# Router stage: token loops rolled over tile pairs, two normalised-row buffers, statistics done in one pass

A Trainium2 kernel in raw Bass, reviewed for correctness before it was run.

## The reference

~~~python
import jax, jax.numpy as jnp
from jax import lax
import numpy as np
D_MODEL = 1024
BATCH = 1
SEQ = 1024
DEPTH = 1
PLE_DIM = 256
EPS = 1e-6
HG_HEADS = 4
HG_DK = 128
HG_DV = 128
HG_WIDTH = HG_HEADS * HG_DK
HG_CHUNK = 64
RET_HEADS = 4
RET_DK = 128
RET_DV = 256
RET_QK_WIDTH = RET_HEADS * RET_DK
RET_V_WIDTH = RET_HEADS * RET_DV
RET_CHUNK = 128
ROPE_BASE = 10000.0
IN_SPLITS = [HG_WIDTH, HG_WIDTH, HG_WIDTH, HG_WIDTH,
             RET_QK_WIDTH, RET_QK_WIDTH, RET_V_WIDTH, RET_V_WIDTH,
             D_MODEL, D_MODEL]
IN_TOTAL = sum(IN_SPLITS)
N_GROUPS = 4
EXPERTS_PER_GROUP = 8
N_EXPERTS = N_GROUPS * EXPERTS_PER_GROUP
TOP_K_IN_GROUP = 2
D_EXPERT = 256
kernel_name = 'hybrid_hgrn2_retention_hmoe_block'
def rmsnorm(x, g):
    xf = x.astype(jnp.float32)
    y = xf * lax.rsqrt(jnp.mean(xf * xf, axis=-1, keepdims=True) + EPS)
    return (y * g.astype(jnp.float32)).astype(x.dtype)
def _chunks(t, n_heads, chunk):
    b, s, w = t.shape
    return t.reshape(b, s // chunk, chunk, n_heads, w // n_heads).transpose(1, 0, 3, 2, 4)
def _unchunks(t):
    nc, b, h, c, d = t.shape
    return t.transpose(1, 0, 3, 2, 4).reshape(b, nc * c, h, d)
def hgrn2_lower_bound(lb_logits, layer):
    sm = jax.nn.softmax(lb_logits.astype(jnp.float32), axis=0)
    return jnp.cumsum(sm, axis=0)[layer]
def hgrn2_mix(q, f_logit, i, g, lb, norm_g):
    B, S, _ = q.shape
    C = HG_CHUNK
    qf = jax.nn.silu(q.astype(jnp.float32))
    z = f_logit.astype(jnp.float32)
    log_f = jnp.logaddexp(jnp.log(lb), jnp.log1p(-lb) + jax.nn.log_sigmoid(z))
    k = -jnp.expm1(log_f)
    qc = _chunks(qf, HG_HEADS, C)
    kc = _chunks(k, HG_HEADS, C)
    lc = _chunks(log_f, HG_HEADS, C)
    vc = _chunks(i.astype(jnp.float32), HG_HEADS, C)
    causal = jnp.tril(jnp.ones((C, C), dtype=bool))[:, :, None]
    def step(state, inp):
        q_, k_, lf, v_ = inp
        b = jnp.cumsum(lf, axis=2)
        diff = b[:, :, :, None, :] - b[:, :, None, :, :]
        decay = jnp.exp(jnp.where(causal, diff, -jnp.inf))
        scores = jnp.einsum('bhtk,bhsk,bhtsk->bhts', q_, k_, decay)
        o = (jnp.einsum('bhts,bhsv->bhtv', scores, v_)
             + jnp.einsum('bhtk,bhkv->bhtv', q_ * jnp.exp(b), state))
        b_last = b[:, :, -1, :]
        new_state = (jnp.exp(b_last)[..., None] * state
                     + jnp.einsum('bhsk,bhsv->bhkv', k_ * jnp.exp(b_last[:, :, None, :] - b), v_))
        return new_state, o
    s0 = jnp.zeros((B, HG_HEADS, HG_DK, HG_DV), jnp.float32)
    _, o = lax.scan(step, s0, (qc, kc, lc, vc))
    o = rmsnorm(_unchunks(o), norm_g).reshape(B, S, HG_HEADS * HG_DV)
    return (o * jax.nn.silu(g.astype(jnp.float32))).astype(q.dtype)
def rotary(t, pos):
    d = t.shape[-1]
    inv = ROPE_BASE ** (-jnp.arange(0, d, 2, dtype=jnp.float32) / d)
    ang = pos[:, None] * inv[None, :]
    cos = jnp.cos(ang)[None, :, None, :]
    sin = jnp.sin(ang)[None, :, None, :]
    t1, t2 = t[..., : d // 2], t[..., d // 2:]
    return jnp.concatenate([t1 * cos - t2 * sin, t1 * sin + t2 * cos], axis=-1)
def retention_mix(q, k, v, g, pos, norm_g):
    B, S, _ = q.shape
    C = RET_CHUNK
    qh = rotary(q.astype(jnp.float32).reshape(B, S, RET_HEADS, RET_DK), pos) * (RET_DK ** -0.5)
    kh = rotary(k.astype(jnp.float32).reshape(B, S, RET_HEADS, RET_DK), pos)
    qc = _chunks(qh.reshape(B, S, RET_QK_WIDTH), RET_HEADS, C)
    kc = _chunks(kh.reshape(B, S, RET_QK_WIDTH), RET_HEADS, C)
    vc = _chunks(v.astype(jnp.float32), RET_HEADS, C)
    lg = jnp.log1p(-jnp.exp2(-5.0 - jnp.arange(RET_HEADS, dtype=jnp.float32)))
    idx = jnp.arange(C, dtype=jnp.float32)
    rel = idx[:, None] - idx[None, :]
    intra = jnp.exp(jnp.where(rel >= 0, rel[None] * lg[:, None, None], -jnp.inf))
    inter = jnp.exp((idx[None, :] + 1.0) * lg[:, None])
    to_state = jnp.exp((C - 1.0 - idx[None, :]) * lg[:, None])
    chunk_decay = jnp.exp(C * lg)
    def step(R, inp):
        q_, k_, v_ = inp
        att = jnp.einsum('bhtk,bhsk->bhts', q_, k_) * intra
        o = (jnp.einsum('bhts,bhsv->bhtv', att, v_)
             + jnp.einsum('bhtk,bhkv->bhtv', q_, R) * inter[:, :, None])
        R = (chunk_decay[:, None, None] * R
             + jnp.einsum('bhsk,bhsv->bhkv', k_ * to_state[:, :, None], v_))
        return R, o
    r0 = jnp.zeros((B, RET_HEADS, RET_DK, RET_DV), jnp.float32)
    _, o = lax.scan(step, r0, (qc, kc, vc))
    o = rmsnorm(_unchunks(o), norm_g).reshape(B, S, RET_V_WIDTH)
    return (o * jax.nn.silu(g.astype(jnp.float32))).astype(q.dtype)
def hier_moe(h, w_rg, b_rg, w_re, b_re, w_gate, w_up, w_down):
    T, D = h.shape
    g_logits = (h @ w_rg).astype(jnp.float32) + b_rg.astype(jnp.float32)
    g_prob = jax.nn.softmax(g_logits, axis=-1)
    g_idx = jnp.argmax(g_logits, axis=-1)
    g_w = jnp.take_along_axis(g_prob, g_idx[:, None], axis=-1)[:, 0]
    e_logits = ((h @ w_re).astype(jnp.float32) + b_re.astype(jnp.float32)).reshape(T, N_GROUPS, EXPERTS_PER_GROUP)
    e_logits = jnp.take_along_axis(e_logits, g_idx[:, None, None], axis=1)[:, 0]
    top_l, top_i = lax.top_k(e_logits, TOP_K_IN_GROUP)
    w = jax.nn.softmax(top_l, axis=-1) * g_w[:, None]
    eid = (g_idx[:, None] * EXPERTS_PER_GROUP + top_i).reshape(-1)
    order = jnp.argsort(eid)
    xs = h[order // TOP_K_IN_GROUP]
    sizes = jnp.bincount(eid, length=N_EXPERTS).astype(jnp.int32)
    a = lax.ragged_dot(xs, w_gate, sizes)
    u = lax.ragged_dot(xs, w_up, sizes)
    ys = lax.ragged_dot(jax.nn.silu(a) * u, w_down, sizes)
    y = jnp.zeros_like(ys).at[order].set(ys).reshape(T, TOP_K_IN_GROUP, D)
    return jnp.einsum('tkd,tk->td', y, w.astype(y.dtype))
def setup_inputs(seed: int = 0) -> dict:
    key = jax.random.key(seed)
    ks = jax.random.split(key, 24)
    f32 = jnp.float32
    def nrm(k, shape, fan):
        return jax.random.normal(k, shape, f32) * (fan ** -0.5)
    def gain(k, shape):
        return 1.0 + 0.02 * jax.random.normal(k, shape, f32)
    return {
        'x': jax.random.normal(ks[0], (BATCH, SEQ, D_MODEL), f32),
        'p': jax.random.normal(ks[1], (DEPTH, BATCH, SEQ, PLE_DIM), f32),
        'mix_norm': gain(ks[2], (DEPTH, D_MODEL)),
        'w_in': nrm(ks[3], (DEPTH, D_MODEL, IN_TOTAL), D_MODEL),
        'hg_lb_logits': 0.5 * jax.random.normal(ks[4], (DEPTH + 1, HG_WIDTH), f32),
        'hg_norm': gain(ks[5], (DEPTH, HG_DV)),
        'ret_norm': gain(ks[6], (DEPTH, RET_DV)),
        'w_branch_a': nrm(ks[7], (DEPTH, HG_WIDTH, D_MODEL), HG_WIDTH),
        'w_branch_b': nrm(ks[8], (DEPTH, RET_V_WIDTH, D_MODEL), RET_V_WIDTH),
        'w_out': nrm(ks[9], (DEPTH, D_MODEL, D_MODEL), D_MODEL),
        'ffn_norm': gain(ks[10], (DEPTH, D_MODEL)),
        'w_router_group': nrm(ks[11], (DEPTH, D_MODEL, N_GROUPS), D_MODEL),
        'b_router_group': 0.01 * jax.random.normal(ks[12], (DEPTH, N_GROUPS), f32),
        'w_router_expert': nrm(ks[13], (DEPTH, D_MODEL, N_EXPERTS), D_MODEL),
        'b_router_expert': 0.01 * jax.random.normal(ks[14], (DEPTH, N_EXPERTS), f32),
        'w_expert_gate': nrm(ks[15], (DEPTH, N_EXPERTS, D_MODEL, D_EXPERT), D_MODEL),
        'w_expert_up': nrm(ks[16], (DEPTH, N_EXPERTS, D_MODEL, D_EXPERT), D_MODEL),
        'w_expert_down': nrm(ks[17], (DEPTH, N_EXPERTS, D_EXPERT, D_MODEL), D_EXPERT),
        'ple_norm': gain(ks[18], (DEPTH, D_MODEL)),
        'w_ple_gate': nrm(ks[19], (DEPTH, D_MODEL, D_MODEL), D_MODEL),
        'w_ple_proj': nrm(ks[20], (DEPTH, PLE_DIM, D_MODEL), PLE_DIM),
        'final_norm': gain(ks[21], (D_MODEL,)),
    }
def reference(x, p, mix_norm, w_in, hg_lb_logits, hg_norm, ret_norm, w_branch_a, w_branch_b, w_out,
              ffn_norm, w_router_group, b_router_group, w_router_expert, b_router_expert,
              w_expert_gate, w_expert_up, w_expert_down, ple_norm, w_ple_gate, w_ple_proj, final_norm):
    B, S, D = x.shape
    pos = jnp.arange(S, dtype=jnp.float32)
    split_at = [int(v) for v in np.cumsum(IN_SPLITS)[:-1]]
    for layer in range(DEPTH):
        h = rmsnorm(x, mix_norm[layer])
        proj = h @ w_in[layer]
        hq, hf, hi, hg, rq, rk, rv, rg, ga, gb = jnp.split(proj, split_at, axis=-1)
        lb = hgrn2_lower_bound(hg_lb_logits, layer)
        ya = hgrn2_mix(hq, hf, hi, hg, lb, hg_norm[layer])
        yb = retention_mix(rq, rk, rv, rg, pos, ret_norm[layer])
        merged = (jax.nn.sigmoid(ga) * (ya @ w_branch_a[layer])
                  + jax.nn.sigmoid(gb) * (yb @ w_branch_b[layer]))
        x = x + merged @ w_out[layer]
        h2 = rmsnorm(x, ffn_norm[layer]).reshape(B * S, D)
        x = x + hier_moe(h2, w_router_group[layer], b_router_group[layer], w_router_expert[layer],
                         b_router_expert[layer], w_expert_gate[layer], w_expert_up[layer],
                         w_expert_down[layer]).reshape(B, S, D)
        hp = rmsnorm(x, ple_norm[layer])
        x = x + jax.nn.sigmoid(hp @ w_ple_gate[layer]) * (p[layer] @ w_ple_proj[layer])
    return rmsnorm(x, final_norm)
_drawn_inputs = setup_inputs
def setup_inputs(seed=0):
    import zlib
    import numpy as np
    out = dict(_drawn_inputs(seed))
    spreads = {}
    factors = {'hg_norm': 10.97,
     'ret_norm': 11.892,
     'b_router_group': 6.343,
     'b_router_expert': 14.468,
     'ple_norm': 64.0,
     'final_norm': 7.563,
     'ffn_norm': 3.167}
    for name, (base, spread) in spreads.items():
        noise = np.random.default_rng([zlib.crc32(name.encode()), seed]).standard_normal(out[name].shape)
        drawn = base * np.exp(spread * noise) if base else spread * noise
        out[name] = __import__('jax').numpy.asarray(drawn.astype(out[name].dtype))
    for name, factor in factors.items():
        out[name] = (out[name] * factor).astype(out[name].dtype)
    return out
~~~

## The kernel before

This version passed the check below.

Parts that the change does not touch are left out, as marked.

~~~python
from contextlib import ExitStack
import numpy as np
import concourse.bass as bass
import concourse.mybir as mybir
F32 = mybir.dt.float32
F32R = mybir.dt.float32r
I32 = mybir.dt.int32
ALU = mybir.AluOpType
ACT = mybir.ActivationFunctionType
AX = mybir.AxisListType
P = 128
S = 1024
D = 1024
KT = D // P
TT = S // P
HALF = 512
EPS = 1e-6
HG_HEADS, HG_DK, HG_DV = 4, 128, 128
HG_CHUNK = 64
HG_NC = S // HG_CHUNK
RET_HEADS, RET_DK, RET_DV = 4, 128, 256
HG_W = HG_HEADS * HG_DV
RET_QK = RET_HEADS * RET_DK
RET_V = RET_HEADS * RET_DV
VW = HG_W + RET_V
HQ, HF, HI, HGATE = 0, HG_W, 2 * HG_W, 3 * HG_W
RQ = 4 * HG_W
RK = RQ + RET_QK
RV = RK + RET_QK
RGATE = RV + RET_V
GA = RGATE + RET_V
GB = GA + D
IN_TOTAL = GB + D
PLE = 256
GROUPS, PER_GROUP = 4, 8
EXPERTS = GROUPS * PER_GROUP
DE = 256
PAIRS = 2 * S
OVER = (PAIRS - 1) // P
COLS = EXPERTS + OVER
LEVELS = [32, 16, 8, 4, 2, 1]
AHEAD = 4
FAR = 1 << 20
TABLES = ("desc", "iota", "earlier", "ones", "pair_ids")
# ... lines 45 to 72 left out
class Memory:
# ... lines 74 to 85 left out
    def sb(self, name, shape, dt=F32):
        return self.ctx.enter_context(self.nc.sbuf_tensor(f"{self.stage}_{name}", shape, dt))
    def ps(self, name, shape):
        return self.ctx.enter_context(self.nc.psum_tensor(f"{self.stage}_{name}", shape, F32))
    def sem(self, name):
        self.sems.append(self.nc.alloc_semaphore(f"{self.stage}_{name}"))
# ... lines 92 to 94 left out
def normalise_input(nc, dram, kept):
    with Memory(nc, "norm") as m:
# ... lines 97 to 156 left out
        def _(dve):
            def statistics(part):
                tiles = slice(part * TT // 2, (part + 1) * TT // 2)
                dve.wait_ge(summed, (part + 1) * TT // 2)
                nc.vector.tensor_scalar(stat[:, 1, tiles], stat[:, 0, tiles], 1.0 / D, EPS,
                                        ALU.mult, ALU.add).then_inc(mean, 1)
                dve.wait_ge(rooted, part + 1)
                nc.vector.reciprocal(stat[:, 3, tiles], stat[:, 2, tiles]).then_inc(rstd, 1)
            statistics(0)
            dve.wait_ge(consts, 32)
            def scale(t, u):
                dve.wait_ge(turned_ok, t + 1)
                if t >= 2:
                    dve.wait_ge(lo_ok, t - 1)
                nc.vector.tensor_tensor(whole[:, u, :, :], turned[:, u, :, :], bc(gain[:], 2, P),
                                        ALU.mult).then_inc(gained, 1)
            def lo(t, u):
                dve.wait_ge(hi_ok, t + 1)
# ... lines 175 to 222 left out
def tokens_out(nc, m, src_hi, src_lo, w_dram, runs, store, act_banks, also=None, slots=None, asked=None):
    W = 256
    BANKS = TT // 2
# ... lines 226 to 234 left out
    def _(sp):
        done = 0
        for n, col in runs:
            if done == 0:
                def pair(i, col=col):
                    for u in range(2):
                        ring.load(sp, i, u, w_dram[:, :, bass.ds(col + (2 * i + u) * W, W)])
# ... lines 242 to 249 left out
    def drain(eng, i, u, banks, mine):
        for b in banks:
            eng.wait_ge(full, (2 * i + u) * BANKS + b + 1)
            store(eng, b, (2 * i + u) * W, sums[:, u, b]).then_inc(stored[mine], 1)
    @block.scalar
    def _(act):
        ring.split_hi(act, 0, 0)
        def pair(i):
            ring.split_hi(act, i, 1)
            drain(act, i, 0, act_banks, True)
# ... lines 260 to 264 left out
    def _(dve):
        ring.split_lo(dve, 0, 0)
        def pair(i):
            ring.split_lo(dve, i, 1)
            if also is not None and also[2] and first(i):
# ... lines 270 to 276 left out
    def _(pe):
        def pair(i):
            for u in range(2):
                pe.wait_ge(ring.lo_ok, 2 * i + u + 1)
# ... lines 281 to 305 left out
def first_weights(dram, stage):
    w_in = dram["w_in"].rearrange("(k p) c -> p k c", p=P)
    cols = {"hgrn": (HF, HQ), "reten": (RQ, RK), "gate": (HGATE, HGATE + P), "merge": (GA, GB)}[stage]
    return [w_in[:, :, c:c + P] for c in cols]
def project_block(nc, pe, ring, kept, i, u, sums, per_done, then=None):
    pe.wait_ge(ring.lo_ok, 2 * i + u + 1)
    for half in range(2):
# ... lines 313 to 317 left out
def hgrn_heads(nc, dram, kept):
    NL = len(LEVELS)
    with Memory(nc, "hgrn") as m:
        ga, gb_, gc = m.sb("sig_z", [P, S]), m.sb("sig_minus_z", [P, S]), m.sb("sig_q", [P, S])
        q, k, b = m.sb("q", [P, S]), m.sb("k", [P, S]), m.sb("b", [P, S])
        X = m.sb("scaled", [P, 3, S])
# ... lines 324 to 354 left out
        SU = 15
        block = m.block()
        @block.sync
        def _(sp):
            sp.dma_start(masks[:], dram["hg_masks"]).then_inc(consts, 16)
            sp.dma_start(reset[:], dram["hg_reset"]).then_inc(consts, 16)
            sp.dma_start(logits[:], dram["hg_lb_logits"]).then_inc(consts, 16)
            for i in range(HG_HEADS):
                ring.load(sp, i, 0, w_in[:, :, HF + i * HG_DK:HF + (i + 1) * HG_DK])
# ... lines 364 to 373 left out
        def _(act):
# ... lines 375 to 377 left out
            nc.scalar.activation(lb[:, 1, :], lb[:, 0, :], ACT.Sigmoid).then_inc(bound, 1)
            nc.scalar.activation(lb[:, 2, :], lb[:, 0, :], ACT.Sigmoid, scale=-1.0).then_inc(bound, 1)
            act.wait_ge(bound, 2)
            def level(i, l):
                act.wait_ge(sub, 2 * NL * i + 2 * l + 2)
                nc.scalar.activation(X[:, l % 3, :], X[:, l % 3, :], ACT.Exp).then_inc(expd, 1)
            def gates(i):
# ... lines 385 to 388 left out
                act.wait_ge(projected, 2 * i + 1)
                nc.scalar.activation(ga[:], sums[:, 1].rearrange("p a b -> p (a b)"), ACT.Sigmoid).then_inc(sig, 1)
                nc.scalar.activation(gb_[:], sums[:, 1].rearrange("p a b -> p (a b)"), ACT.Sigmoid,
                                     scale=-1.0).then_inc(sig, 1)
                act.wait_ge(sig, 4 * i + 1)
                nc.scalar.activation(ga[:], ga[:], ACT.Ln, bias=lb[:, 1, bass.ds(i, 1)],
                                     scale=lb[:, 2, bass.ds(i, 1)]).then_inc(sig, 1)
                act.wait_ge(qk, 3 * i + 2)
                nc.scalar.activation(gb_[:], b[:], ACT.Exp).then_inc(since, 1)
# ... lines 398 to 401 left out
                act.wait_ge(projected, 2 * i + 2)
                nc.scalar.activation(gc[:], sums[:, 0].rearrange("p a b -> p (a b)"), ACT.Sigmoid).then_inc(sig, 1)
            gates(0)
            def head(i):
# ... lines 406 to 426 left out
        def _(dve):
# ... lines 428 to 432 left out
            dve.wait_ge(consts, 48)
            nc.vector.tensor_tensor(lb[:, 0, :], logits[:, 0, :], logits[:, 1, :], ALU.subtract).then_inc(bound_d, 1)
            dve.wait_ge(zeroed, 3)
            dve.wait_ge(bound, 2)
# ... lines 437 to 446 left out
            def gated(i):
                dve.wait_ge(sig, 4 * i + 2)
                nc.vector.tensor_scalar(k[:], gb_[:], lb[:, 2, bass.ds(i, 1)], None, ALU.mult).then_inc(qk, 1)
                dve.wait_ge(sig, 4 * i + 3)
                nc.vector.tensor_tensor_scan(b[:], reset[:], ga[:], 0.0, ALU.mult, ALU.add).then_inc(qk, 1)
                dve.wait_ge(qk, 3 * i + 2)
                exponents(0)
# ... lines 454 to 458 left out
                dve.wait_ge(sig, 4 * i + 4)
                nc.vector.tensor_tensor(q[:], sums[:, 0].rearrange("p a b -> p (a b)"), gc[:], ALU.mult).then_inc(qk, 1)
            gated(0)
            def head(i):
# ... lines 463 to 476 left out
                def states(g):
                    dve.wait_ge(kv_ok, 2 * i + g + 1)
                    for c in range(8 * g, min(8 * g + 8, SU)):
                        if c:
                            dve.wait_ge(state_ok, SU * i + c)
                        nc.vector.scalar_tensor_tensor(
                            out=state[:, c + 1, :], in0=state[:, c, :],
                            scalar=ends[:, c:c + 1],
                            in1=(kv, outs)[c % 2][:, (c // 2) % 4, :], op0=ALU.mult, op1=ALU.add).then_inc(state_ok, 1)
                products(0)
                exponents(2)
# ... lines 488 to 522 left out
        def _(pe):
# ... lines 524 to 533 left out
            def head(i):
                def pair(n):
                    l = (n - 1) % (NL + 1)
                    if l < NL:
# ... lines 538 to 608 left out
def retention_heads(nc, dram, kept):
    NC = TT
    with Memory(nc, "reten") as m:
# ... lines 612 to 639 left out
        SU = NC - 1
        H = P // 2
        block = m.block()
        @block.sync
        def _(sp):
            for tile, name in ((cos, "cos"), (sin, "sin"), (intra, "ret_intra"), (inter, "ret_inter"),
                               (to_state, "ret_to_state"), (decay, "ret_decay")):
                sp.dma_start(tile[:], dram[name]).then_inc(consts, 16)
            def head(i):
                if not at(i, RET_HEADS - 1):
# ... lines 650 to 666 left out
        def _(act):
# ... lines 668 to 670 left out
            def head(i):
# ... lines 672 to 676 left out
                for u in range(2):
                    act.wait_ge(projected, 2 * i + u + 1)
                    nc.scalar.copy(raw[:, u, :], sums[:, u].rearrange("p a b -> p (a b)")).then_inc(copied, 1)
                if not at(i, RET_HEADS - 1):
                    ring.split_hi(act, i + 1, 1)
                def keys(half):
                    act.wait_ge(consts, 16 * 6)
                    act.wait_ge(k_turned, 2 * i + half + 1)
                    nc.scalar.activation(k_tok[:, 4 * half:4 * half + 4, :], keys_ps[:], ACT.Copy,
                                         scale=to_state[:, bass.ds(i, 1)]).then_inc(k_tok_ok, 1)
                keys(0)
                keys(1)
# ... lines 689 to 694 left out
        def _(dve):
# ... lines 696 to 700 left out
            def head(i):
# ... lines 702 to 711 left out
                for u in range(2):
                    nc.vector.tensor_tensor(rot[:, u, :], rot[:, u, :], swapped[:, u, :], ALU.add).then_inc(rot_ok, 1)
                dve.wait_ge(rot_ok, 2 * i + 1)
                nc.vector.tensor_tensor(q_in[:].rearrange("p (n c) -> p n c", c=P),
# ... lines 716 to 723 left out
                def states(g):
                    dve.wait_ge(kv_ok, 4 * i + g + 1)
                    for c in range(2 * g, min(2 * g + 2, SU)):
                        if c:
                            dve.wait_ge(state_ok, SU * i + c)
                        nc.vector.scalar_tensor_tensor(out=state[:, c + 1, :], in0=state[:, c, :],
                                                       scalar=decay[:, bass.ds(i, 1)], in1=kv[:, c % 2, :],
                                                       op0=ALU.mult, op1=ALU.add).then_inc(state_ok, 1)
                score(0)
                score(1)
# ... lines 734 to 737 left out
        def _(pe):
# ... lines 739 to 745 left out
            def head(i):
                if not at(i, RET_HEADS - 1):
                    project(i + 1)
                def keys(half):
# ... lines 750 to 754 left out
                    mm.then_inc(k_turned, 1)
                def pair(half):
                    if half or not first(i):
                        pe.wait_ge(scored, 2 * i + half)
# ... lines 759 to 800 left out
def gate_heads(nc, dram, kept):
    NJ = VW // P
    HG_PAIRS = HG_W // (2 * P)
    HEADS = HG_HEADS + RET_HEADS
    with Memory(nc, "gate") as m:
# ... lines 806 to 833 left out
        def _(sp):
            sp.dma_start(hg_gain[:], dram["hg_norm"]).then_inc(consts, 16)
            sp.dma_start(ret_gain[:], dram["ret_norm"]).then_inc(consts, 16)
            def pair(i):
                for u in range(2):
                    col = HGATE + (2 * i + u) * P if is_hg(i) else RGATE + (2 * i + u - HG_W // P) * P
# ... lines 840 to 843 left out
        def _(act):
            ring.split_hi(act, 0, 0)
            ring.split_hi(act, 0, 1)
            def squares(t):
                for n, (a, b) in enumerate(((0, HG_W), (HG_W, VW))):
                    if not first(t):
                        act.wait_ge(reduced, 2 * t - 1 + n)
                    nc.scalar.activation(sq[:, a:b], values[:, bass.ds(t, 1), a:b].rearrange("p o c -> p (o c)"),
                                         ACT.Square).then_inc(squared, 1)
            over(act, TT, squares)
            act.wait_ge(means, 2)
            nc.scalar.activation(root[:], mean[:], ACT.Sqrt).then_inc(rooted, 1)
            def pair(i):
                for u in range(2):
                    t = 2 * i + u
# ... lines 859 to 870 left out
        def _(dve):
            ring.split_lo(dve, 0, 0)
            ring.split_lo(dve, 0, 1)
            def sums(t):
                dve.wait_ge(squared, 2 * t + 1)
                nc.vector.reduce_sum(mean[:, bass.ds(t, 1), 0:HG_HEADS].rearrange("p o h -> p (o h)"),
                                     sq[:, 0:HG_W].rearrange("p (h c) -> p h c", c=HG_DV), AX.X).then_inc(reduced, 1)
                dve.wait_ge(squared, 2 * t + 2)
                nc.vector.reduce_sum(mean[:, bass.ds(t, 1), HG_HEADS:HEADS].rearrange("p o h -> p (o h)"),
                                     sq[:, HG_W:VW].rearrange("p (h c) -> p h c", c=RET_DV), AX.X).then_inc(reduced, 1)
            over(dve, TT, sums)
            dve.wait_ge(reduced, 2 * TT)
            nc.vector.tensor_scalar(mean[:, :, 0:HG_HEADS], mean[:, :, 0:HG_HEADS], 1.0 / HG_DV, EPS,
                                    ALU.mult, ALU.add).then_inc(means, 1)
            nc.vector.tensor_scalar(mean[:, :, HG_HEADS:HEADS], mean[:, :, HG_HEADS:HEADS], 1.0 / RET_DV, EPS,
                                    ALU.mult, ALU.add).then_inc(means, 1)
            dve.wait_ge(rooted, 1)
            nc.vector.reciprocal(rstd[:], root[:]).then_inc(rstd_ok, 1)
            dve.wait_ge(rstd_ok, 1)
            dve.wait_ge(consts, 32)
            def scale(i, u):
                t = 2 * i + u
                if not (first(i) and u == 0):
                    dve.wait_ge(turned_ok, t)
                head = bass.ds(t, 1) if is_hg(i) else bass.ds(i - HG_PAIRS + HG_HEADS, 1)
                nc.vector.tensor_tensor(scaled[:], values[:, :, bass.ds(t * P, P)],
                                        rstd[:, :, head].to_broadcast([P, TT, P]), ALU.mult).then_inc(scaled_ok, 1)
            scale(0, 0)
            def pair(i):
                for u in range(2):
                    t = 2 * i + u
# ... lines 902 to 905 left out
                    dve.wait_ge(silu_ok, t + 1)
                    dve.wait_ge(turned_ok, t + 1)
                    if not (first(i) and u == 0):
                        dve.wait_ge(lo_ok, t)
# ... lines 910 to 920 left out
        def _(pe):
            project_block(nc, pe, ring, kept, 0, 0, gates[:, 0], projected)
            def pair(i):
                for u in range(2):
                    t = 2 * i + u
# ... lines 926 to 932 left out
                    for j in range(TT):
                        mm = nc.tensor.transpose(turned[:, u, j, :], scaled[:, j, :], ident[:])
                    mm.then_inc(turned_ok, 1)
            over_pairs(pe, pair)
def merge_branches(nc, dram, kept):
    KA, KB = HG_W // P, RET_V // P
    with Memory(nc, "merge") as m:
# ... lines 940 to 954 left out
        def _(sp):
# ... lines 956 to 961 left out
            load(0, 1)
            def tile(c):
                load(c, 2)
                load(c, 3)
# ... lines 966 to 973 left out
        def _(act):
            ring.split_hi(act, 0, 0)
            def tile(c):
                ring.split_hi(act, *slot(c, 1))
                for n in range(2):
# ... lines 979 to 988 left out
        def _(dve):
            ring.split_lo(dve, 0, 0)
            def tile(c):
                for n in range(1, 4):
                    ring.split_lo(dve, *slot(c, n), kt=kts[n])
# ... lines 994 to 1001 left out
                if not first(c):
                    dve.wait_ge(stored, 16 * c)
                nc.vector.tensor_tensor(merged[:], sig[:, 0], sig[:, 1], ALU.add).then_inc(merged_ok, 1)
            over(dve, KT, tile)
        @block.tensor
        def _(pe):
            def tile(c):
                for n in range(2):
                    i, u = slot(c, n)
# ... lines 1011 to 1021 left out
                            (ring.hi[:, u, k, :], ring.lo[:, u, k, :],
                             y_hi[:, 4 * half:4 * half + 4, (j0 + k) * P:(j0 + k + 1) * P],
                             y_lo[:, j0 + k, half * HALF:(half + 1) * HALF].rearrange("p (a b) -> p a b", b=P))
                            for k in range(kt)])
                    mm.then_inc(multiplied, 1)
            over(pe, KT, tile)
def project_out(nc, dram, kept):
    with Memory(nc, "out") as m:
        x2 = kept["x2"]
        m_hi, m_lo = m.sb("m_hi", [P, KT, S], F32R), m.sb("m_lo", [P, KT, S], F32R)
        x_ok = m.sem("x_ok")
        slots = Ring.slots(m, KT, 256, "w")
        asked = [m.sem(f"asked{u}") for u in range(2)]
        with Memory(nc, "outsplit") as n:
            raw = n.sb("raw", [P, KT, S])
            loaded = [n.sem(f"loaded{k}") for k in range(KT)]
            hi_ok, lo_ok = n.sem("hi_ok"), n.sem("lo_ok")
            block = n.block()
            @block.sync
            def _(sp):
                for k in range(KT):
                    sp.dma_start(raw[:, k], dram["merged"][k * P:(k + 1) * P, :]).then_inc(loaded[k], 16)
                for u in range(2):
                    src = dram["w_out"].rearrange("(k p) c -> p k c", p=P)[:, :, u * 256:(u + 1) * 256]
                    sp.dma_start(slots[0][:, u], src).then_inc(asked[u], 16)
            @block.scalar
            def _(act):
                for k in range(KT):
                    act.wait_ge(loaded[k], 16)
                    nc.scalar.copy(m_hi[:, k], raw[:, k]).then_inc(hi_ok, 1)
            @block.vector
            def _(dve):
                for k in range(KT):
                    dve.wait_ge(hi_ok, k + 1)
                    nc.vector.tensor_tensor(m_lo[:, k], raw[:, k], m_hi[:, k].bitcast(F32),
                                            ALU.subtract).then_inc(lo_ok, 1)
                dve.wait_ge(lo_ok, KT)
        def load_x(sp):
            sp.dma_start(x2[:], dram["x"].rearrange("(t p) d -> p t d", p=P)).then_inc(x_ok, 16)
        def store(eng, b, col, psum):
            dst = x2[:, 2 * b:2 * b + 2, bass.ds(col, 256)]
            return nc.vector.tensor_tensor(dst, psum, dst, ALU.add)
        tokens_out(nc, m, m_hi, m_lo, dram["w_out"], [(D // 512, 0)], store, [], (load_x, x_ok, 16), slots, asked)
def route(nc, dram, kept):
    R = GROUPS + EXPERTS
    NX = 4
    with Memory(nc, "route") as m:
        x2, ident, logits = kept["x2"], kept["ident"], kept["logits"]
        sq = m.sb("sq", [P, D])
        xn = m.sb("xn", [P, NX, D])
        stat = m.sb("stat", [P, 4, TT])
        whole = m.sb("whole", [P, 2, KT, P])
        w = m.sb("w", [P, KT, R])
        bias = m.sb("bias", [P, R])
        turned = m.ps("turned", [P, 2, KT, P])
        sums = m.ps("sums", [P, 2, HALF])
        consts, rows_out = m.sem("consts"), [m.sem(f"rows_out{b}") for b in range(NX)]
        summed, mean, rooted, rstd = m.sem("summed"), m.sem("mean"), m.sem("rooted"), m.sem("rstd")
        scaled, turned_ok, gained = m.sem("scaled"), m.sem("turned_ok"), m.sem("gained")
        routed, logits_ok = m.sem("routed"), m.sem("logits_ok")
        gain = kept["ffn_gain"]
        block = m.block()
        @block.sync
        def _(sp):
            with nc.allow_non_contiguous_dma("router weights have 4 and 32 columns"):
                sp.dma_start(gain[:], dram["ffn_norm"]).then_inc(consts, 16)
                sp.dma_start(w[:, :, 0:GROUPS], dram["w_rg"].rearrange("(k p) c -> p k c", p=P)).then_inc(consts, 16)
                sp.dma_start(w[:, :, GROUPS:R], dram["w_re"].rearrange("(k p) c -> p k c", p=P)).then_inc(consts, 16)
                sp.dma_start(bias[:, 0:GROUPS], dram["b_rg"].to_broadcast([P, GROUPS])).then_inc(consts, 16)
                sp.dma_start(bias[:, GROUPS:R], dram["b_re"].to_broadcast([P, EXPERTS])).then_inc(consts, 16)
            for tile in range(TT):
                sp.wait_ge(scaled, tile + 1)
                sp.dma_start(dram["rows"][tile * P:(tile + 1) * P, :], xn[:, tile % NX, :]).then_inc(rows_out[tile % NX], 16)
            for name in TABLES:
                sp.dma_start(kept[name][:], dram[name]).then_inc(kept["tables_in"], 16)
            for b in range(NX):
                sp.wait_ge(rows_out[b], 16 * TT // NX)
        @block.scalar
        def _(act):
            def statistics(part):
                tiles = range(part * TT // 2, (part + 1) * TT // 2)
                for t in tiles:
                    if t:
                        act.wait_ge(summed, t)
                    nc.scalar.activation(sq[:], x2[:, t, :], ACT.Square,
                                         accum_out=stat[:, 0, t:t + 1]).then_inc(summed, 1)
                act.wait_ge(mean, part + 1)
                nc.scalar.activation(stat[:, 2, tiles[0]:tiles[-1] + 1], stat[:, 1, tiles[0]:tiles[-1] + 1],
                                     ACT.Sqrt).then_inc(rooted, 1)
                act.wait_ge(rstd, part + 1)
            for t in range(TT):
                if t % (TT // 2) == 0:
                    statistics(t // (TT // 2))
                b = t % NX
                if t >= NX:
                    act.wait_ge(turned_ok, t - NX + 1)
                    act.wait_ge(rows_out[b], 16 * (t // NX))
                nc.scalar.activation(xn[:, b, :], x2[:, t, :], ACT.Copy, scale=stat[:, 3, t:t + 1]).then_inc(scaled, 1)
        @block.vector
        def _(dve):
            def statistics(part):
                tiles = slice(part * TT // 2, (part + 1) * TT // 2)
                dve.wait_ge(summed, (part + 1) * TT // 2)
                nc.vector.tensor_scalar(stat[:, 1, tiles], stat[:, 0, tiles], 1.0 / D, EPS,
                                        ALU.mult, ALU.add).then_inc(mean, 1)
                dve.wait_ge(rooted, part + 1)
                nc.vector.reciprocal(stat[:, 3, tiles], stat[:, 2, tiles]).then_inc(rstd, 1)
            statistics(0)
            dve.wait_ge(consts, 80)
            def scale(t, u, old):
                dve.wait_ge(turned_ok, t + 1)
                if old:
                    dve.wait_ge(routed, t - 1)
                nc.vector.tensor_tensor(whole[:, u], turned[:, u], bc(gain[:], 2, P), ALU.mult).then_inc(gained, 1)
            scale(0, 0, False)
            for t in range(TT):
                if t == 1:
                    statistics(1)
                if t + 1 < TT:
                    scale(t + 1, (t + 1) % 2, t >= 1)
                dve.wait_ge(routed, t + 1)
                nc.vector.tensor_tensor(logits[:, t, :], sums[:, t % 2, 0:R], bias[:], ALU.add).then_inc(logits_ok, 1)
        @block.tensor
        def _(pe):
            pe.wait_ge(consts, 80)
            def turn(t):
                pe.wait_ge(scaled, t + 1)
                if t >= 2:
                    pe.wait_ge(gained, t - 1)
                for k in range(KT):
                    mm = nc.tensor.transpose(turned[:, t % 2, k, :], xn[:, t % NX, k * P:(k + 1) * P], ident[:])
                mm.then_inc(turned_ok, 1)
            turn(0)
            for t in range(TT):
                if t + 1 < TT:
                    turn(t + 1)
                pe.wait_ge(gained, t + 1)
                if t >= 2:
                    pe.wait_ge(logits_ok, t - 1)
                for k in range(KT):
                    mm = nc.tensor.matmul(sums[:, t % 2, 0:R], whole[:, t % 2, k, :], w[:, k, :],
                                          start=(k == 0), stop=(k == KT - 1))
                mm.then_inc(routed, 1)
def place(nc, dram, kept):
    T, G, E, N = TT, GROUPS, EXPERTS, PER_GROUP
    with Memory(nc, "place") as m:
        L = kept["logits"]
        names = ("gmax", "gsum", "gw", "gbest", "m1", "m2", "best", "p2", "den", "inv")
        small = {n: m.sb(n, [P, T]) for n in names}
        g4, g4b, gone = m.sb("g4", [P, T, G]), m.sb("g4b", [P, T, G]), m.sb("gone", [P, T, G])
        all32 = m.sb("all32", [P, T, G, N])
        e8, e8b, s8 = m.sb("e8", [P, T, N]), m.sb("e8b", [P, T, N]), m.sb("s8", [P, T, N])
        one8 = m.sb("one8", [P, 2, T, N])
        chosen = m.sb("chosen", [P, 2, T, E])
        either = m.sb("either", [P, T, E])
        prod = m.sb("prod", [P, 2, T, E])
        rank, base, ide = m.sb("rank", [P, 2, T]), m.sb("base", [P, 2, T]), m.sb("ide", [P, 2, T])
        rank_i, tile_i, row_i = (m.sb(n, [P, 2, T], I32) for n in ("rank_i", "tile_i", "row_i"))
        tile_f, row_f, is_over, col = (m.sb(n, [P, 2, T]) for n in ("tile_f", "row_f", "is_over", "col"))
        cnt_i, cnt_j, more = m.sb("cnt_i", [P, E], I32), m.sb("cnt_j", [P, E], I32), m.sb("more", [P, E])
        incl, excl = m.sb("incl", [P, E]), m.sb("excl", [P, E])
        below = m.sb("below", [P, OVER, E])
        owner = m.sb("owner", [P, OVER + 1])
        rows1 = m.sb("rows1", [P, 2 * T, P])
        cols1 = m.sb("cols1", [P, 2 * T, COLS])
        colv = m.sb("colv", [P, 2 * T, 2, COLS])
        full = m.sb("full", [P, 2, COLS])
        empty = m.sb("empty", [P, 2, COLS])
        desc, iota, earlier, ones, ids = (kept[n] for n in ("desc", "iota", "earlier", "ones", "pair_ids"))
        before = m.sb("before", [P, T + 1, E])
        ranks = m.sb("ranks", [P, T, E])
        ps_rank = m.ps("ps_rank", [P, T, E])
        ps_count = m.ps("ps_count", [P, HALF])
        ps_slots = m.ps("ps_slots", [P, HALF])
        consts, v, a, pe_ok = kept["tables_in"], m.sem("dve"), m.sem("act"), m.sem("pe")
        block = m.block()
        @block.sync
        def _(sp):
            for b in range(AHEAD):
                load_gate_up(sp, dram, kept["w_gu"], b, b, kept["gu_in"][b])
                load_down(sp, dram, kept["w_d"], b, b, kept["d_in"][b])
        marks = {}
        @block.vector
        def _(dve):
            V = nc.vector
            steps = Steps(dve, v)
            link = steps.link
            dve.wait_ge(consts, 80)
# ... lines 1210 to 1319 left out
def run_experts(nc, dram, kept):
    KD = DE // P
    with Memory(nc, "moe") as m:
# ... lines 1323 to 1343 left out
        ROUNDS = EXPERTS // AHEAD
        def gather(pool, b, column, sem):
            pool.indirect_dma_start(x[:, b, :], None, dram["rows"],
                                    bass.IndirectOffsetOnAxis(ap=slots[:, column, 0:1], axis=0),
                                    bounds_check=S - 1, oob_is_err=False).then_inc(sem, 16)
        def scatter(pool, b, column, sem):
            pool.indirect_dma_start(dram["results"], bass.IndirectOffsetOnAxis(ap=slots[:, column, 1:2], axis=0),
                                    y[:, b, :], None, bounds_check=PAIRS - 1, oob_is_err=False).then_inc(sem, 16)
        def turn_x(b):
            for k in range(KT):
# ... lines 1354 to 1431 left out
        def _(act):
            def store(t, b, old):
                act.wait_ge(down_ok, t + 1)
                if old is not None:
                    act.wait_ge(scattered[b], old)
                nc.scalar.copy(y[:, b, 0:HALF], ps_y[:, 0, :]).then_inc(y_act, 1)
            def step(i):
# ... lines 1439 to 1460 left out
        def _(dve):
            def gained(e, u, old):
                dve.wait_ge(x_turned, e + 1)
                if old:
                    dve.wait_ge(gu_ok, e - 1)
                nc.vector.tensor_tensor(xT[:, u], ps_x[:], bc(gain[:], 2, P), ALU.mult).then_inc(xT_ok, 1)
            def store(t, b, old):
                dve.wait_ge(down_ok, t + 1)
                if old is not None:
                    dve.wait_ge(scattered[b], old)
                nc.vector.tensor_copy(y[:, b, HALF:D], ps_y[:, 1, :]).then_inc(y_dve, 1)
            gained(0, 0, False)
# ... lines 1473 to 1490 left out
        def _(pe):
            def turn(i, b, e, old):
                pe.wait_ge(gathered[b], 16 * i + 16)
                if old:
                    pe.wait_ge(xT_ok, e)
                turn_x(b).then_inc(x_turned, 1)
            def last_down(e, b, i, old):
                pe.wait_ge(hT_ok, e + 1)
                pe.wait_ge(d_in[b], 16 * i + 16)
# ... lines 1500 to 1533 left out
def finish(nc, dram, kept, out):
    KP = PLE // P
    with Memory(nc, "fin") as m:
# ... lines 1537 to 1588 left out
        def _(act):
            A = nc.scalar
# ... lines 1591 to 1593 left out
            def front(t):
                act.wait_ge(added, 2 * t + 2)
                if t >= 1:
                    act.wait_ge(summed, t)
                    act.wait_ge(summed2, t - 1)
                    act.wait_ge(mean2, t - 1)
                u = t % 2
                A.activation(sq[:], x2[:, t, :], ACT.Square, accum_out=stat[:, u, 0:1]).then_inc(summed, 1)
                act.wait_ge(mean, t + 1)
                A.activation(stat[:, u, 2:3], stat[:, u, 1:2], ACT.Sqrt).then_inc(rooted, 1)
                act.wait_ge(rstd, t + 1)
                if t >= 1:
                    act.wait_ge(turned_ok, t)
                A.activation(xn[:], x2[:, t, :], ACT.Copy, scale=stat[:, u, 3:4]).then_inc(scaled, 1)
            def operands(t):
                u = t % 2
                act.wait_ge(gained, t + 1)
                if t >= 2:
                    act.wait_ge(gate_mm, t - 1)
                A.copy(t_hi[:, u], whole[:]).then_inc(hi_ok, 1)
                act.wait_ge(p_turned_ok, t + 1)
                if t >= 2:
# ... lines 1616 to 1622 left out
            def back(t):
                u = t % 2
                act.wait_ge(mixed, 2 * t + 2)
                act.wait_ge(summed, min(t + 2, TT))
                A.activation(sq[:], x2[:, t, :], ACT.Square, accum_out=stat[:, u, 4:5]).then_inc(summed2, 1)
                act.wait_ge(mean2, t + 1)
                A.activation(stat[:, u, 6:7], stat[:, u, 5:6], ACT.Sqrt).then_inc(rooted2, 1)
            for k in range(KT // 2):
                split(k)
# ... lines 1632 to 1643 left out
        def _(dve):
            V = nc.vector
# ... lines 1646 to 1649 left out
            def add_experts(t):
                u = t % 2
                dve.wait_ge(rows_in[u], 32 * (t // 2) + 32)
                for k in range(2):
                    if k:
                        dve.wait_ge(added, 2 * t + 1)
                    V.scalar_tensor_tensor(out=x2[:, t, :], in0=r[:, u, k, :], scalar=weight[:, k, t:t + 1],
                                           in1=x2[:, t, :], op0=ALU.mult, op1=ALU.add).then_inc(added, 1)
            def front(t):
                u = t % 2
                dve.wait_ge(summed, t + 1)
                V.tensor_scalar(stat[:, u, 1:2], stat[:, u, 0:1], 1.0 / D, EPS, ALU.mult, ALU.add).then_inc(mean, 1)
                dve.wait_ge(rooted, t + 1)
                V.reciprocal(stat[:, u, 3:4], stat[:, u, 2:3]).then_inc(rstd, 1)
                dve.wait_ge(turned_ok, t + 1)
                if t >= 1:
                    dve.wait_ge(lo_ok, t)
                V.tensor_tensor(whole[:], turned[:], bc(ple_gain[:], 2, P), ALU.mult).then_inc(gained, 1)
                dve.wait_ge(hi_ok, t + 1)
                V.tensor_tensor(t_lo[:, u], whole[:], t_hi[:, u].bitcast(F32), ALU.subtract).then_inc(lo_ok, 1)
            def back(t):
                u = t % 2
# ... lines 1672 to 1674 left out
                dve.wait_ge(mixed, 2 * t + 1)
                V.tensor_tensor(x2[:, t, :], x2[:, t, :], gate[:], ALU.add).then_inc(mixed, 1)
                if t + 2 < TT:
                    add_experts(t + 2)
                dve.wait_ge(summed2, t + 1)
                V.tensor_scalar(stat[:, u, 5:6], stat[:, u, 4:5], 1.0 / D, EPS, ALU.mult, ALU.add).then_inc(mean2, 1)
                dve.wait_ge(rooted2, t + 1)
                V.reciprocal(stat[:, u, 7:8], stat[:, u, 6:7]).then_inc(rstd2, 1)
                dve.wait_ge(rstd2, t + 1)
                if t >= 1:
# ... lines 1685 to 1700 left out
        def _(pe):
            def front(t):
                pe.wait_ge(scaled, t + 1)
                if t >= 1:
                    pe.wait_ge(gained, t)
                for k in range(KT):
                    mm = nc.tensor.transpose(turned[:, k, :], xn[:, k * P:(k + 1) * P], ident[:])
                mm.then_inc(turned_ok, 1)
                pe.wait_ge(p_in[t % 2], 16 * (t // 2) + 16)
                if t >= 1:
# ... lines 1711 to 1737 left out
def shape_constants():
# ... lines 1739 to 1744 left out
    c["hg_reset"] = np.tile((np.arange(S) % HG_CHUNK != 0).astype(f32), (P, 1))
    inv = f32(10000.0) ** (-np.arange(0, RET_DK, 2, dtype=f32) / f32(RET_DK))
    angle = np.arange(S, dtype=f32)[None, :] * inv[:, None]
    c["cos"] = np.tile(np.cos(angle), (2, 1)).astype(f32)
# ... lines 1749 to 1756 left out
    c["ret_inter"] = np.tile(inter[None], (P, 1, 1)).astype(f32)
    c["ret_to_state"] = np.exp((P - 1.0 - idx[:, None]) * lg[None, :]).astype(f32)
    c["desc"] = np.tile(np.arange(PER_GROUP, 0, -1, dtype=f32), (P, 1))
    c["iota"] = np.tile(np.arange(P, dtype=f32), (P, 1))
# ... lines 1761 to 1765 left out
    c["ret_decay"] = np.tile(np.exp(P * lg)[None, :], (P, 1)).astype(f32)
    return c
def build(nc, dram, out):
    dram = dict(dram)
    Memory.sems.clear()
    dram["rows"] = nc.dram_tensor("rows", [S, D], F32, kind="Internal").ap()
    dram["results"] = nc.dram_tensor("results", [PAIRS, D], F32, kind="Internal").ap()
    dram["merged"] = nc.dram_tensor("merged", [D, S], F32, kind="Internal").ap()
# ... lines 1774 to 1817 left out
def layout(x, p, mix_norm, w_in, hg_lb_logits, hg_norm, ret_norm, w_branch_a, w_branch_b, w_out,
           ffn_norm, w_router_group, b_router_group, w_router_expert, b_router_expert,
           w_expert_gate, w_expert_up, w_expert_down, ple_norm, w_ple_gate, w_ple_proj, final_norm):
    def turned(v):
        return np.ascontiguousarray(np.asarray(v).reshape(-1, P).T)
    a = {
# ... lines 1824 to 1835 left out
def kernel(**inputs):
# ... lines 1837 to 1840 left out
    dram = {n: nc.dram_tensor(n, a.shape, mybir.dt.from_np(a.dtype), kind="ExternalInput").ap()
            for n, a in arrays.items()}
    out = nc.dram_tensor("out", (S, D), F32, kind="ExternalOutput").ap()
# ... lines 1844 to 1847 left out
~~~

## The change

The router stage normalises each 128-token tile, stores it to the `rows` DRAM tensor, transposes it, applies the gain and multiplies by the router weights. This version writes the SP, DVE and PE token loops as a body over a pair of tiles, run by the kernel's `over` helper, so fewer instructions are emitted. The buffer `xn` goes from four slots to two, matching the parity `u` used by the other double buffers. The mean-square statistics of all eight tiles are computed in one pass before any tile is scaled.

~~~diff
--- before.py
+++ after.py
@@ -1063,20 +1063,19 @@
             return nc.vector.tensor_tensor(dst, psum, dst, ALU.add)
         tokens_out(nc, m, m_hi, m_lo, dram["w_out"], [(D // 512, 0)], store, [], (load_x, x_ok, 16), slots, asked)
 def route(nc, dram, kept):
     R = GROUPS + EXPERTS
-    NX = 4
     with Memory(nc, "route") as m:
         x2, ident, logits = kept["x2"], kept["ident"], kept["logits"]
         sq = m.sb("sq", [P, D])
-        xn = m.sb("xn", [P, NX, D])
+        xn = m.sb("xn", [P, 2, D])
         stat = m.sb("stat", [P, 4, TT])
         whole = m.sb("whole", [P, 2, KT, P])
         w = m.sb("w", [P, KT, R])
         bias = m.sb("bias", [P, R])
         turned = m.ps("turned", [P, 2, KT, P])
         sums = m.ps("sums", [P, 2, HALF])
-        consts, rows_out = m.sem("consts"), [m.sem(f"rows_out{b}") for b in range(NX)]
+        consts, rows_out = m.sem("consts"), [m.sem(f"rows_out{u}") for u in range(2)]
         summed, mean, rooted, rstd = m.sem("summed"), m.sem("mean"), m.sem("rooted"), m.sem("rstd")
         scaled, turned_ok, gained = m.sem("scaled"), m.sem("turned_ok"), m.sem("gained")
         routed, logits_ok = m.sem("routed"), m.sem("logits_ok")
         gain = kept["ffn_gain"]
@@ -1088,81 +1087,79 @@
                 sp.dma_start(w[:, :, 0:GROUPS], dram["w_rg"].rearrange("(k p) c -> p k c", p=P)).then_inc(consts, 16)
                 sp.dma_start(w[:, :, GROUPS:R], dram["w_re"].rearrange("(k p) c -> p k c", p=P)).then_inc(consts, 16)
                 sp.dma_start(bias[:, 0:GROUPS], dram["b_rg"].to_broadcast([P, GROUPS])).then_inc(consts, 16)
                 sp.dma_start(bias[:, GROUPS:R], dram["b_re"].to_broadcast([P, EXPERTS])).then_inc(consts, 16)
-            for tile in range(TT):
-                sp.wait_ge(scaled, tile + 1)
-                sp.dma_start(dram["rows"][tile * P:(tile + 1) * P, :], xn[:, tile % NX, :]).then_inc(rows_out[tile % NX], 16)
+            def pair(i):
+                for u in range(2):
+                    t = 2 * i + u
+                    sp.wait_ge(scaled, t + 1)
+                    sp.dma_start(dram["rows"][bass.ds(t * P, P), :], xn[:, u, :]).then_inc(rows_out[u], 16)
+            over(sp, TT // 2, pair)
             for name in TABLES:
                 sp.dma_start(kept[name][:], dram[name]).then_inc(kept["tables_in"], 16)
-            for b in range(NX):
-                sp.wait_ge(rows_out[b], 16 * TT // NX)
+            for u in range(2):
+                sp.wait_ge(rows_out[u], 16 * TT // 2)
         @block.scalar
         def _(act):
-            def statistics(part):
-                tiles = range(part * TT // 2, (part + 1) * TT // 2)
-                for t in tiles:
-                    if t:
-                        act.wait_ge(summed, t)
-                    nc.scalar.activation(sq[:], x2[:, t, :], ACT.Square,
-                                         accum_out=stat[:, 0, t:t + 1]).then_inc(summed, 1)
-                act.wait_ge(mean, part + 1)
-                nc.scalar.activation(stat[:, 2, tiles[0]:tiles[-1] + 1], stat[:, 1, tiles[0]:tiles[-1] + 1],
-                                     ACT.Sqrt).then_inc(rooted, 1)
-                act.wait_ge(rstd, part + 1)
             for t in range(TT):
-                if t % (TT // 2) == 0:
-                    statistics(t // (TT // 2))
-                b = t % NX
-                if t >= NX:
-                    act.wait_ge(turned_ok, t - NX + 1)
-                    act.wait_ge(rows_out[b], 16 * (t // NX))
-                nc.scalar.activation(xn[:, b, :], x2[:, t, :], ACT.Copy, scale=stat[:, 3, t:t + 1]).then_inc(scaled, 1)
+                if t:
+                    act.wait_ge(summed, t)
+                nc.scalar.activation(sq[:], x2[:, t, :], ACT.Square, accum_out=stat[:, 0, t:t + 1]).then_inc(summed, 1)
+            act.wait_ge(mean, 1)
+            nc.scalar.activation(stat[:, 2, :], stat[:, 1, :], ACT.Sqrt).then_inc(rooted, 1)
+            act.wait_ge(rstd, 1)
+            for t in range(TT):
+                u = t % 2
+                if t >= 2:
+                    act.wait_ge(turned_ok, t - 1)
+                    act.wait_ge(rows_out[u], 16 * (t // 2))
+                nc.scalar.activation(xn[:, u, :], x2[:, t, :], ACT.Copy, scale=stat[:, 3, t:t + 1]).then_inc(scaled, 1)
         @block.vector
         def _(dve):
-            def statistics(part):
-                tiles = slice(part * TT // 2, (part + 1) * TT // 2)
-                dve.wait_ge(summed, (part + 1) * TT // 2)
-                nc.vector.tensor_scalar(stat[:, 1, tiles], stat[:, 0, tiles], 1.0 / D, EPS,
-                                        ALU.mult, ALU.add).then_inc(mean, 1)
-                dve.wait_ge(rooted, part + 1)
-                nc.vector.reciprocal(stat[:, 3, tiles], stat[:, 2, tiles]).then_inc(rstd, 1)
-            statistics(0)
+            dve.wait_ge(summed, TT)
+            nc.vector.tensor_scalar(stat[:, 1, :], stat[:, 0, :], 1.0 / D, EPS, ALU.mult, ALU.add).then_inc(mean, 1)
+            dve.wait_ge(rooted, 1)
+            nc.vector.reciprocal(stat[:, 3, :], stat[:, 2, :]).then_inc(rstd, 1)
             dve.wait_ge(consts, 80)
             def scale(t, u, old):
                 dve.wait_ge(turned_ok, t + 1)
                 if old:
                     dve.wait_ge(routed, t - 1)
                 nc.vector.tensor_tensor(whole[:, u], turned[:, u], bc(gain[:], 2, P), ALU.mult).then_inc(gained, 1)
+            def pair(i):
+                for u in range(2):
+                    t = 2 * i + u
+                    if not (at(i, TT // 2 - 1) and u == 1):
+                        scale(t + 1, 1 - u, not (first(i) and u == 0))
+                    dve.wait_ge(routed, t + 1)
+                    nc.vector.tensor_tensor(logits[:, bass.ds(t, 1), :].rearrange("p o r -> p (o r)"), sums[:, u, 0:R],
+                                            bias[:], ALU.add).then_inc(logits_ok, 1)
             scale(0, 0, False)
-            for t in range(TT):
-                if t == 1:
-                    statistics(1)
-                if t + 1 < TT:
-                    scale(t + 1, (t + 1) % 2, t >= 1)
-                dve.wait_ge(routed, t + 1)
-                nc.vector.tensor_tensor(logits[:, t, :], sums[:, t % 2, 0:R], bias[:], ALU.add).then_inc(logits_ok, 1)
+            over(dve, TT // 2, pair)
         @block.tensor
         def _(pe):
             pe.wait_ge(consts, 80)
-            def turn(t):
+            def turn(t, u, old):
                 pe.wait_ge(scaled, t + 1)
-                if t >= 2:
+                if old:
                     pe.wait_ge(gained, t - 1)
                 for k in range(KT):
-                    mm = nc.tensor.transpose(turned[:, t % 2, k, :], xn[:, t % NX, k * P:(k + 1) * P], ident[:])
+                    mm = nc.tensor.transpose(turned[:, u, k, :], xn[:, u, k * P:(k + 1) * P], ident[:])
                 mm.then_inc(turned_ok, 1)
-            turn(0)
-            for t in range(TT):
-                if t + 1 < TT:
-                    turn(t + 1)
-                pe.wait_ge(gained, t + 1)
-                if t >= 2:
-                    pe.wait_ge(logits_ok, t - 1)
-                for k in range(KT):
-                    mm = nc.tensor.matmul(sums[:, t % 2, 0:R], whole[:, t % 2, k, :], w[:, k, :],
-                                          start=(k == 0), stop=(k == KT - 1))
-                mm.then_inc(routed, 1)
+            def pair(i):
+                for u in range(2):
+                    t = 2 * i + u
+                    if not (at(i, TT // 2 - 1) and u == 1):
+                        turn(t + 1, 1 - u, not (first(i) and u == 0))
+                    pe.wait_ge(gained, t + 1)
+                    if not first(i):
+                        pe.wait_ge(logits_ok, t - 1)
+                    for k in range(KT):
+                        mm = nc.tensor.matmul(sums[:, u, 0:R], whole[:, u, k, :], w[:, k, :],
+                                              start=(k == 0), stop=(k == KT - 1))
+                    mm.then_inc(routed, 1)
+            turn(0, 0, False)
+            over(pe, TT // 2, pair)
 def place(nc, dram, kept):
     T, G, E, N = TT, GROUPS, EXPERTS, PER_GROUP
     with Memory(nc, "place") as m:
         L = kept["logits"]
~~~

## The check

The check is the build for the chip, then a run in the instruction-level simulator with its race detector on. The run must end, and the outputs must be finite and agree with the reference within bounds. The ways it can end:

A. it passes
B. a data race: two accesses to the same memory (SBUF, PSUM or DRAM) that nothing orders, a PSUM bank conflict among them
C. a semaphore race: a wait that different increments can meet, or an increment or clear that is not ordered with a wait and can change what the wait sees
D. deadlock or hang: instructions wait on each other for ever, whether the build finds the cycle, the simulator stops, or the run times out
E. NaN or inf turns up in an output or on the way
F. wrong values: finite, but they differ from the reference by more than the check allows
G. a read of memory that was never written or still holds another tile's data, or an access out of bounds
H. the build refuses the kernel: no space, an operand or instruction that the hardware rules do not allow, or a check of the builder such as low-precision accumulation
I. the chip stops the program with an error

## The review, before the run

**`xn`, two slots, the least trusted place.** ACT writes `xn[:, u, :]`; the store DMA and the PE transposes read it.
- Before overwriting, ACT waits `act.wait_ge(turned_ok, t - 1)` and `act.wait_ge(rows_out[u], 16 * (t // 2))`.
- At t=2 this means `turned_ok` ≥ 1 (tile 0 transposed) and `rows_out[0]` ≥ 16 (tile 0 stored). At t=3 it means 2 and `rows_out[1]` ≥ 16. At t=7 it means 6 and `rows_out[1]` ≥ 48, which covers tiles 1, 3 and 5.
- Both readers of tile t-2 are covered on every trip. They read only after `scaled` reaches t+1.

**`rows_out` as a DMA semaphore.** Tiles t and t+2 share one semaphore. The Trainium skill's "DMA: Bandwidth & Descriptors" page warns that two DMAs in flight on one semaphore can satisfy a wait early. Here SP issues tile t+2 only after `scaled` ≥ t+3, and ACT raises that only after `rows_out[u]` shows tile t complete. At most one DMA per semaphore is in flight. Four stores of 16 give 64, which equals the final `16 * TT // 2`.

**Statistics.**
- `summed` reaches 8 and DVE waits `TT`. `mean`, `rooted` and `rstd` each reach 1 and are awaited at 1.
- `sq` is rewritten only after `summed` ≥ t. `stat` rows 0 to 3 each have one producer, and the next engine waits on it.
- The statistics handshake does not depend on PE, so it cannot close a cycle through PE.

**`turned` (PE to DVE).** `turn(t, u, old)` waits `gained` ≥ t-1 when `old`. The calls are tile 0 False, tile 1 False, tile 2 onward True. Tile 2 waits for 1, tile 7 for 6. Each half is 8·128·4 = 4 KiB, two whole banks, so writing one half never shares a bank with DVE reading the other.

**`whole` (DVE to PE).** `scale` waits `routed` ≥ t-1 from tile 2 onward, so the matmuls of tile t-2 have finished. PE waits `gained` ≥ t+1 before its matmuls.

**`sums`.** Each parity has its own 2 KiB bank. `if not first(i)` makes tiles 2 and 3 wait `logits_ok` ≥ 1 and 2, the same as the old `t >= 2`. Each accumulation group opens with `start=(k == 0)` in its own bank.

**Deadlock.**
- PE does turn(t+1), then matmul(t). DVE does scale(t+1), then logits(t).
- turn(t+1) needs `scaled` t+2, and ACT needs `turned_ok` t and the store of tile t-1. All of these belong to earlier tiles.
- scale(t+1) needs turn(t+1), which PE issues first, and matmul(t-1). There is no cycle.
- The last pair skips tile 8 through `at(i, TT // 2 - 1) and u == 1`. Totals are `scaled`, `turned_ok`, `gained`, `routed` and `logits_ok` at 8 each.

**Helpers.** `over`, `at` and `first` are not shown. The guard is safe only if the last trip is peeled with a Python integer. Otherwise the stage would wait for a ninth tile. Retention already guards with `at(i, RET_HEADS - 1)` to stop projecting past its last head, also with four trips. `over(act, TT, squares)` depends on `first` in the same way.

**Dynamic addresses.** `logits[:, bass.ds(t, 1), :].rearrange(...)` as a DVE output matches the existing `mean[:, bass.ds(t, 1), ...]`. `dram["rows"][bass.ds(t * P, P), :]` covers disjoint 128-row blocks ending at 1024. Register waits with arithmetic already exist, as in `2 * t - 1 + n`.

**Rest.** `consts` counts 5·16 = 80 before PE and DVE use the weights, bias or gain. SBUF use falls by 8 KiB per partition. The arithmetic and operand dtypes are unchanged. The gather of `rows` in a later stage follows the final SP waits.

The remaining doubt is the hidden loop helper and the first visible dynamic store into `rows`.

Chances: A 90%, B 2%, C 2%, D 2%, E 0.5%, F 1%, G 1%, H 1%, I 0.5%.

Forecast: A.

## The result

The version passed the check.

## Why

The pass agrees with what the printed lines show. No earlier try and no run with a part left out is printed, so every slip below is reasoned from the code and was not run.

**`xn` with two slots.** Tile t overwrites the slot of tile t-2, which has two readers. The transposes are covered by `act.wait_ge(turned_ok, t - 1)`, and the store by `act.wait_ge(rows_out[u], 16 * (t // 2))`. At t=2 the values are 1 and 16, and at t=7 they are 6 and 48. Asking for `t - 2` transposes would let ACT write a slot that PE may still be reading. Keeping the four-slot waits, which began at `t >= NX`, would leave tiles 2 and 3 without any wait.

**`rows_out`.** Each parity has its own semaphore. The store of tile t+2 needs `scaled` at t+3, which ACT raises only after tile t's store has completed. So one semaphore has at most one store in flight. A single semaphore for both parities could let the parts of two stores together make up a count, which the Trainium skill's "DMA: Bandwidth & Descriptors" page warns against.

**The guards on `turned` and `whole`.** `turn(t + 1, 1 - u, not (first(i) and u == 0))` is unguarded for tile 1 and guarded from tile 2. That wait is for `gained` ≥ t. PE has already waited for the same value before the matmuls of tile t-1, which stand ahead of it in PE's order.

The same holds for `scale(t + 1, ...)`, which waits for `routed` ≥ t after the previous logits step waited for that value. These two guards therefore repeat an order that exists. A wrong `old` flag there would by itself probably break nothing.

**`sums`.** `if not first(i)` guards tiles 2 to 7, exactly as `t >= 2` did. Each parity lies in its own 2 KiB bank.

**No cycle.** PE places the transposes of t+1 ahead of the matmuls of t, and DVE places the scaling of t+1 ahead of the logits of t. After the statistics, ACT's write of tile t+1 waits only for the transposes and store of tile t-1. Within this stage the statistics need only ACT and DVE.

**The end of the loop.** With i = 3 and u = 1, t is 7, and `if not (at(i, TT // 2 - 1) and u == 1)` omits tile 8. Without that test PE would wait for `scaled` 9, while ACT stops at 8. The run would hang. The guard is Python `not` and `and`, so `at` has to be decided when the body is traced.

**Rolled and unrolled engines together.** ACT remains a Python `range` loop while SP, DVE and PE go through `over`. The waits in the token loops use absolute counts that only grow, to 8, or to 64 for each `rows_out`, so both forms agree on the numbers.

**Not settled.** The body of `over` is not printed, so the evidence does not show what instructions it emits. The pass shows that its trips, the waits computed from `t` and `bass.ds(t * P, P)` gave a result within the check's bounds here. It does not show whether the single statistics pass or the smaller `xn` changed the speed.

## On a chip

A simulator pass does not show that the chip's `Sqrt` returns the simulator's values: the skill page "ScalarE: Activation LUTs" describes it as a table-built approximation with a loose error budget. How closely the simulator follows those tables, or the chip's timing of the stores and loops, nothing shown tells.

## The review in hindsight

The forecast was right. The deciding step was to treat `xn` as a slot with two readers and to put numbers on both waits at t=2, 3 and 7. The per-engine order in the deadlock paragraph then showed that the waits it lists point to an earlier tile or to an earlier step of the same tile.

The treatment of the hidden helpers was sound. The review compared the `at` guard with the existing `at(i, RET_HEADS - 1)` in retention and kept the rest of the doubt in its chances.

One thing could have been sharper. The review presents the `old` guards as what orders `turned` and `whole`. The preceding step on the same engine has already waited for the same count, `pe.wait_ge(gained, t + 1)` on PE and `dve.wait_ge(routed, t + 1)` on DVE. So those flags carry less risk than the two ACT waits on `xn`. This does not change the forecast.

## What to carry to other kernels

When a buffer's slot count shrinks, list every reader of a slot and recompute each reuse wait with the new distance, including the first trips that formerly needed none. When a static loop becomes a body over pairs, put numbers on the first pair and the last pair, and check that lookahead work stops where the producer stops. When two DMAs share a semaphore and a wait counts only the first, check that the second cannot be issued until the first has reached its full count.
